# A change to a kernel

A Trainium2 kernel in Tile for eight cores. Each change is traced through the code before it is run; then its result is given, and at the end why.

## The inputs

From the reference program:

~~~python
D_MODEL = 1024
BATCH = 1
SEQ = 1024
DEPTH = 1
GRID_W = 64
CTX_LEN = 256
N_MIXERS = 2
M_HEADS = 4
M_DV = D_MODEL // M_HEADS
M_DK = M_DV // 2
M_CHUNK = 128
M_PROJ = 2 * M_HEADS * M_DK + 2 * M_HEADS * M_DV + 4 * M_HEADS
F_GROUPS = 8
F_GROUP_DIM = D_MODEL // F_GROUPS
FFN_DIM = 2816
CONV_W = 3
EPS = 1e-6
kernel_name = "hybrid_mlstm_fourier_dit_block"
_drawn_inputs = setup_float32
def setup_float32(seed: int = 0) -> dict:
    key = jax.random.key(0)
    ks = jax.random.split(key, 24)
    D, F = D_MODEL, FFN_DIM
    NA = (DEPTH + N_MIXERS - 1) // N_MIXERS
    NB = DEPTH // N_MIXERS
    nrm = jax.random.normal
    x = nrm(ks[0], (BATCH, SEQ, D), jnp.float32)
    c = nrm(ks[1], (BATCH, D), jnp.float32)
    ctx = nrm(ks[2], (BATCH, CTX_LEN, D), jnp.float32)
    c_ctx = nrm(ks[3], (D,), jnp.float32)
    ada_w = nrm(ks[4], (DEPTH, D, 6 * D), jnp.float32) * D ** -0.5
    ada_b = 0.02 * nrm(ks[5], (DEPTH, 6 * D), jnp.float32)
    pre_mix_g = 1.0 + 0.05 * nrm(ks[6], (DEPTH, D), jnp.float32)
    post_mix_g = 1.0 + 0.05 * nrm(ks[7], (DEPTH, D), jnp.float32)
    pre_ffn_g = 1.0 + 0.05 * nrm(ks[8], (DEPTH, D), jnp.float32)
    post_ffn_g = 1.0 + 0.05 * nrm(ks[9], (DEPTH, D), jnp.float32)
    ffn_up_w = nrm(ks[10], (DEPTH, D, 2 * F), jnp.float32) * D ** -0.5
    ffn_conv_w = nrm(ks[11], (DEPTH, CONV_W, F), jnp.float32) * CONV_W ** -0.5
    ffn_conv_b = 0.02 * nrm(ks[12], (DEPTH, F), jnp.float32)
    ffn_down_w = nrm(ks[13], (DEPTH, F, D), jnp.float32) * F ** -0.5
    m_in_w = nrm(ks[14], (NA, D, M_PROJ), jnp.float32) * D ** -0.5
    lin_b = 0.02 * nrm(ks[15], (NA, M_PROJ - 4 * M_HEADS), jnp.float32)
    f_base = jnp.linspace(3.0, 6.0, M_HEADS, dtype=jnp.float32)
    gn = 0.1 * nrm(ks[16], (NA, 4, M_HEADS), jnp.float32)
    gate_b = gn + jnp.stack([jnp.zeros_like(f_base), f_base, jnp.zeros_like(f_base), f_base])[None]
    m_in_b = jnp.concatenate([lin_b, gate_b.reshape(NA, 4 * M_HEADS)], axis=-1)
    m_norm_g = 1.0 + 0.05 * nrm(ks[17], (NA, M_HEADS * M_DV), jnp.float32)
    m_out_w = nrm(ks[18], (NA, M_HEADS * M_DV, D), jnp.float32) * (M_HEADS * M_DV) ** -0.5
    f_out_w = nrm(ks[19], (NB, D, D), jnp.float32) * D ** -0.5
    f_out_b = 0.02 * nrm(ks[20], (NB, D), jnp.float32)
    return {"x": x, "c": c, "ctx": ctx, "c_ctx": c_ctx,
            "ada_w": ada_w, "ada_b": ada_b,
            "pre_mix_g": pre_mix_g, "post_mix_g": post_mix_g,
            "pre_ffn_g": pre_ffn_g, "post_ffn_g": post_ffn_g,
            "ffn_up_w": ffn_up_w, "ffn_conv_w": ffn_conv_w, "ffn_conv_b": ffn_conv_b,
            "ffn_down_w": ffn_down_w,
            "m_in_w": m_in_w, "m_in_b": m_in_b, "m_norm_g": m_norm_g, "m_out_w": m_out_w,
            "f_out_w": f_out_w, "f_out_b": f_out_b}
def setup_float32(seed=0):
    import zlib
    import numpy as np
    out = dict(_drawn_inputs(seed))
    spreads = {}
    factors = {'ffn_conv_b': 7.751}
    for name, (base, spread) in spreads.items():
        noise = np.random.default_rng([zlib.crc32(name.encode()), seed]).standard_normal(out[name].shape)
        drawn = base * np.exp(spread * noise) if base else spread * noise
        out[name] = __import__('jax').numpy.asarray(drawn.astype(out[name].dtype))
    for name, factor in factors.items():
        out[name] = (out[name] * factor).astype(out[name].dtype)
    return out
def setup_inputs():
    return {k: jnp.asarray(v).astype(jnp.bfloat16) for k, v in setup_float32(0).items()}
~~~

## The kernel

This version passes the check below. Parts that the changes do not touch are left out, as marked.

~~~python
import concourse.bass as bass
from concourse import libnrt, mybir
AX = ("core_a", "core_b", "hbm")
BF = mybir.dt.bfloat16
F32 = mybir.dt.float32
ACT = mybir.ActivationFunctionType
ALU = mybir.AluOpType
AXX = mybir.AxisListType.X
EPS = 1e-6
NEG = -1e30
def input_shard_spec():
    return {
        "c": (None, AX),
        "c_ctx": (AX,),
        "ada_w": (None, AX, None),
    }
def kernel(tc, ins, outs):
    nc = tc.nc
    out = outs[0]
    V, S, G, T = nc.vector, nc.scalar, nc.gpsimd, nc.tensor
    ds = bass.ds
    pid = nc.partition_id()
    hd = pid // 2
    par = pid % 2
    partner = hd * 2 + par * (-1) + 1
# ... lines 26 to 29 left out
    ) as psp, tc.psum_pool(name="pacc", bufs=1) as pacc:
        def ps(shape, dtype=F32):
            return psp.tile(shape, dtype, name="ps", tag="ps")
        def st(shape, dtype, name, tag=None):
            return sb.tile(shape, dtype, name=name, tag=tag or name)
        S.preload_act_table_set("natural_log_exp_and_others")
        adaw = st([128, 6144], BF, "adaw")
        nc.sync.dma_start(out=adaw[:, 0:2048], in_=ins["ada_w"][0, :, 0:2048])
        c2 = st([128, 2], BF, "c2")
        S.dma_start(out=c2[:, 0:1], in_=ins["c"][0].unsqueeze(1))
        S.dma_start(out=c2[:, 1:2], in_=ins["c_ctx"][:].unsqueeze(1))
        xx = [st([128, 2, 2, 1024], BF, f"xx{n}", tag=f"w{n}") for n in range(3)]
        xt = [xx[i // 2][:, 0, i % 2] for i in range(6)]
        xs = [xx[i // 2][:, 1, i % 2] for i in range(6)]
        for i in range(4):
            nc.sync.dma_start(
# ... lines 46 to 51 left out
        vr2 = st([88, 128], BF, "vr2")
        def rows(ap):
            return ap.rearrange("(a b) -> a b", b=128)
        S.dma_start(out=vr[0:48, :], in_=rows(ins["ada_b"][0]))
        S.dma_start(out=vr[48:56, :], in_=rows(ins["pre_mix_g"][0]))
        idf = st([128, 128], F32, "idf")
        G.memset(idf[:], 1.0)
        G.affine_select(out=idf[:], in_=idf[:], compare_op=ALU.is_equal, fill=0.0, base=0, pattern=[[-1, 128]], channel_multiplier=1)
        idb = st([128, 128], BF, "idb")
# ... lines 61 to 65 left out
        onesb = st([1, 128], BF, "onesb")
# ... lines 67 to 71 left out
        brow = st([1, 516], BF, "brow")
        b16 = st([1, 16], BF, "b16")
        G.dma_start(out=b16[:], in_=b_in[0:1, 3072:3088])
        G.dma_start(out=brow[:, 0:256], in_=b_in[0:1, ds(hd * 256 + 1024, 256)])
        G.dma_start(out=brow[:, 260:516], in_=b_in[0:1, ds(hd * 256 + 2048, 256)])
        G.dma_start(out=vr[82:83, :], in_=b_in[0:1, ds(hd * 128, 128)])
        G.dma_start(out=vr[83:84, :], in_=b_in[0:1, ds(hd * 128 + 512, 128)])
        for row, name in [(56, "pre_ffn_g"), (64, "post_mix_g"), (72, "post_ffn_g")]:
            S.dma_start(out=vr[row : row + 8, :], in_=rows(ins[name][0]))
        S.dma_start(out=vr[80:82, :], in_=rows(ins["m_norm_g"][0, ds(hd * 256, 256)]))
# ... lines 82 to 85 left out
        msk = st([128, 2, 128], BF, "msk")
        def rsq(o, i, scale):
            G.tensor_scalar(out=o, in0=i, scalar1=scale, scalar2=EPS, op0=ALU.mult, op1=ALU.add)
            G.tensor_tensor(o, o, mhalf[:, 0 : o.shape[1]], op=ALU.pow)
        w3 = w_in[0].rearrange("(k p) n -> p k n", p=128)
        gw16 = st([128, 8, 16], BF, "gw16")
        wkk = st([128, 8, 128], BF, "wkk")
        wq = st([128, 8, 128], BF, "wq")
        wv = st([128, 8, 260], BF, "wv")
        wo = st([128, 8, 256], BF, "wo")
        wout = [st([128, 4, 1024], BF, f"wout{i}", tag=f"w{9 + i}") for i in range(2)]
        xr = st([128, 1024], BF, "xr")
        u3 = ins["ffn_up_w"][0].rearrange("(k p) n -> p k n", p=128)
        d3 = ins["ffn_down_w"][0].rearrange("(f p) n -> p f n", p=128)
        pieces = []
        for g in range(6):
            pieces += [("u", 2 * g)] + ([("u", 2 * g + 1)] if g < 5 else [])
            if g > 0:
                pieces.append(("d", g - 1))
        pieces.append(("d", 5))
        slots = [f"w{i}" for i in (0, 1, 2, 3, 4, 5, 6, 7, 8, 9, 10, 0, 1, 2, 3, 4, 5)]
        fw = {}
        def load(n, gate=None):
            kind, q = pieces[n]
            t = st([128, 4096], BF, f"fw{n}", tag=slots[n])
            if gate is not None:
                V.tensor_copy(t[0:1, 0:1], gate)
                V.tensor_copy(t[0:1, 2048:2049], gate)
            if kind == "u":
                v = t[:].rearrange("p (a k n) -> p a k n", a=2, k=8)
                for a in range(2):
                    nc.sync.dma_start(out=v[:, a], in_=u3[:, :, a * 2816 + q * 256 : a * 2816 + q * 256 + 256])
            else:
                v = t[:].rearrange("p (f n) -> p f n", n=1024)
                for h in range(2 if q < 5 else 1):
                    nc.sync.dma_start(out=v[:, 2 * h : 2 * h + 2], in_=d3[:, 4 * q + 2 * h : 4 * q + 2 * h + 2, :])
            fw[(kind, q)] = v
        adas = st([128, 96], F32, "adas")
        adr1 = st([128, 8, 32], F32, "adr1")
        adr2 = st([128, 8, 64], F32, "adr2")
        mx = st([128, 2], F32, "mx")
        mall = st([128, 8, 2], F32, "mall")
        stx = st([128, 258], BF, "stx")
        stall = st([128, 8, 258], BF, "stall")
        yT = st([128, 2, 512], BF, "yT")
# ... lines 131 to 137 left out
        ) as cc:
            sems = list(cc.sems)
            def bcast(o, i, **kw):
                s = sems.pop(0)
                inc = cc.remote_dma_broadcast_einops(o, i, remote_sem=s, **kw)
                cc.wait_inc(s, inc, acquire=[o])
# ... lines 144 to 148 left out
            V.tensor_tensor(csil[:], c2[:], ce[:], op=ALU.mult)
            pa = ps([128, 32])
            for ct in range(16):
                T.matmul(pa[:, 2 * ct : 2 * ct + 2], lhsT=adaw[:, ct * 128 : (ct + 1) * 128], rhs=csil[:], start=True, stop=True)
            V.tensor_copy(adas[:, 0:32], pa[:, 0:32])
            bcast(adr1[:], adas[:, 0:32], repeat="R p f -> S p R f")
            V.tensor_copy(gw16[0:1, 0, 0:1], adas[0:1, 0:1])
            nc.sync.dma_start(out=gw16[:], in_=w3[:, :, 3072:3088])
            nc.sync.dma_start(out=wv[:, :, 0:256], in_=w3[:, :, ds(hd * 256 + 1024, 256)])
            nc.sync.dma_start(out=wq[:], in_=w3[:, :, ds(hd * 128, 128)])
            nc.sync.dma_start(out=wkk[:], in_=w3[:, :, ds(hd * 128 + 512, 128)])
            nc.sync.dma_start(out=adaw[:, 2048:6144], in_=ins["ada_w"][0, :, 2048:6144])
            nc.sync.dma_start(out=wo[:], in_=w3[:, :, ds(hd * 256 + 2048, 256)])
            G.dma_start(out=vr2[0:66, :], in_=ins["ffn_conv_w"][0].rearrange("j (a b) -> (j a) b", b=128))
            G.dma_start(out=vr2[66:88, :], in_=rows(ins["ffn_conv_b"][0]))
            wo3 = ins["m_out_w"][0].rearrange("(k p) n -> p k n", p=128)
            for i in range(2):
                nc.sync.dma_start(out=wout[i][:], in_=wo3[:, 4 * i : 4 * i + 4, :])
            nc.sync.dma_start(out=xr[0:64, :], in_=x[0, ds(pid * 64, 64), :])
            nc.sync.dma_start(out=xr[64:128, :], in_=x[0, ds(hd * (-128) + par * 64 + 896, 64), :])
            for n in range(3):
                load(n)
            pv = ps([128, 128], BF)
            T.transpose(pv[:], vr[:], idb[:])
            vt = st([128, 128], F32, "vt")
            V.tensor_copy(vt[:], pv[:])
            b16v = b16[:].rearrange("p (g h) -> p g h", h=4)
            V.tensor_copy(brow[:, 256:258].unsqueeze(2), b16v[:, ds(par * 2, 2), ds(hd, 1)])
            V.tensor_copy(brow[:, 258:260].unsqueeze(2), b16v[:, ds(par * (-2) + 2, 2), ds(hd, 1)])
            ss = st([128, 6], F32, "ss")
            rs = st([128, 6], F32, "rs")
            junk = st([128, 1024], BF, "junk")
            junk2 = st([128, 1024], BF, "junk2")
            order = [2, 3, 4, 5, 0, 1]
            for n, i in enumerate(order):
                if n % 2 == 0:
                    S.activation(junk[:], xt[i], ACT.Square, accum_out=ss[:, i : i + 1])
                else:
                    V.scalar_tensor_tensor(junk2[:], in0=xt[i], scalar=1.0, in1=xt[i], op0=ALU.mult, op1=ALU.mult, accum_out=ss[:, i : i + 1])
                    lo = order[n - 1]
                    rsq(rs[:, lo : lo + 2], ss[:, lo : lo + 2], 1.0 / 1024)
            for i in order:
                V.tensor_scalar_mul(xs[i], xt[i], rs[:, i : i + 1])
            ptx = [ps([128, 2, 512], BF) for _ in range(4)]
            for i in range(4):
                for k in range(8):
                    T.transpose(ptx[k // 2][:, k % 2, i * 128 : (i + 1) * 128], xs[2 + i][:, k * 128 : (k + 1) * 128], idb[:])
            ptc = [pacc.tile([128, 4, 256], BF, name="ptc", tag=f"acc{i}") for i in range(2)]
            for i in range(2):
                for k in range(8):
                    T.transpose(ptc[k // 4][:, k % 4, i * 128 : (i + 1) * 128], xs[i][:, k * 128 : (k + 1) * 128], idb[:])
            pb = [ps([128, 260]), ps([128, 256])]
            T.matmul(pb[0][:], lhsT=onesb[:], rhs=brow[:, 0:260], start=True, stop=True)
            T.matmul(pb[1][:], lhsT=onesb[:], rhs=brow[:, 260:516], start=True, stop=True)
            bb = st([128, 516], F32, "bb")
            S.copy(bb[:, 0:260], pb[0][:])
            S.copy(bb[:, 260:516], pb[1][:])
            mod = st([128, 48, 2], F32, "mod")
            V.tensor_reduce(out=mod[:, 0:16, :].rearrange("p a b -> p (a b)"), in_=adr1[:].rearrange("p r f -> p f r"), axis=AXX, op=ALU.add)
            B1 = st([128, 8, 2], F32, "B1")
            A1 = st([128, 8, 2], F32, "A1")
# ... lines 210 to 213 left out
            hxT = st([128, 8, 768], BF, "hxT")
            def affine(o, i, a, b, act):
                if act:
                    S.activation(o, i, ACT.Identity, scale=a, bias=b)
                else:
                    V.tensor_scalar(out=o, in0=i, scalar1=a, scalar2=b, op0=ALU.mult, op1=ALU.add)
            kk = (0, 2, 1, 3, 4, 6, 5, 7)
            for k in kk:
                affine(hxT[:, k, 256:768], ptx[k // 2][:, k % 2, :], A1[:, k, 0:1], B1[:, k, 0:1], k // 2 % 2)
# ... lines 223 to 230 left out
            V.memset(vv[:, :, 256:257], 1.0)
            def vmm(p, i, k):
                T.matmul(p[:], lhsT=hxT[:, k, i * 128 : (i + 1) * 128], rhs=wv[:, k, :], start=(k == 0), stop=(k == 7))
            def vevac(p, i):
                V.tensor_tensor(lz[:, :, i], p[:, 256:258], bb[:, 256:258], op=ALU.add)
                if i >= 2:
                    V.tensor_tensor(lz[:, :, 11 - i], p[:, 258:260], bb[:, 258:260], op=ALU.add)
                V.tensor_tensor(vv[:, i, 0:256], p[:, 0:256], bb[:, 0:256], op=ALU.add)
# ... lines 239 to 254 left out
            def oproj(j):
                p = ps([128, 256])
                for k in range(8):
                    T.matmul(p[:], lhsT=hxT[:, k, 256 + j * 128 : 384 + j * 128], rhs=wo[:, k, :], start=(k == 0), stop=(k == 7))
                V.tensor_tensor(sg[:, j, :], p[:], bb[:, 260:516], op=ALU.add)
                S.activation(sg[:, j, :], sg[:, j, :], ACT.Tanh, scale=0.5)
            lf = st([128, 10], F32, "lf")
            V.scalar_tensor_tensor(lf[:], in0=z, scalar=-1.0, in1=z, op0=ALU.mult, op1=ALU.max)
            S.activation(lf[:], lf[:], ACT.Exp, scale=-1.0)
            ln = S.activation(lf[:], lf[:], ACT.Ln, bias=1.0)
# ... lines 265 to 297 left out
            dm = st([128, 8], F32, "dm")
            def diag(d):
                pd = ps([128, 4, 128])
                for j in range(4):
                    col = 2 + j if d == 0 else 6 + j
                    T.matmul(pd[:, j, :], lhsT=ab[:, col : col + 1].to_broadcast([128, 128]), rhs=idb[:], start=True, stop=False)
                    T.matmul(pd[:, j, :], lhsT=idb[:], rhs=msk[:, 1 - d, :], start=False, stop=True)
                V.tensor_reduce(out=dm[:, 4 * d : 4 * d + 4], in_=pd[:], axis=AXX, op=ALU.max)
# ... lines 306 to 322 left out
            M = st([128, 8], F32, "M")
# ... lines 324 to 334 left out
            pgc = st([128, 2, 8], BF, "pgc")
            pgb = st([128, 2, 1024], BF, "pgb")
            vt2 = st([128, 88], F32, "vt2")
            ng = st([128, 2], F32, "ng")
            pa2 = ps([128, 64])
            for ct in range(32):
                T.matmul(pa2[:, 2 * ct : 2 * ct + 2], lhsT=adaw[:, (16 + ct) * 128 : (17 + ct) * 128], rhs=csil[:], start=True, stop=True)
            S.copy(adas[:, 32:96], pa2[:])
            bcast(adr2[:], adas[:, 32:96], repeat="R p f -> S p R f")
            def ada_cols():
                V.tensor_reduce(out=mod[:, 16:48, :].rearrange("p a b -> p (a b)"), in_=adr2[:].rearrange("p r f -> p f r"), axis=AXX, op=ALU.add)
                V.tensor_tensor(mv[:], mod[:, 16:48, 0], vt[:, 16:48], op=ALU.add)
                V.scalar_tensor_tensor(A2[:], in0=mv[:, 16:24], scalar=1.0, in1=vt[:, 56:64], op0=ALU.add, op1=ALU.mult)
                V.tensor_tensor(pgc[:, 0, :], mv[:, 0:8], vt[:, 64:72], op=ALU.mult)
                V.tensor_tensor(pgc[:, 1, :], mv[:, 24:32], vt[:, 72:80], op=ALU.mult)
                V.tensor_scalar_mul(ng[:], vt[:, 80:82], 0.5)
            def ada_rows():
                for a in range(2):
                    for hf in range(2):
                        p = ps([128, 4, 128])
                        for k in range(4):
                            kx = hf * 4 + k
                            T.matmul(p[:, k, :], lhsT=pgc[:, a, kx : kx + 1].to_broadcast([128, 128]), rhs=idb[:], start=True, stop=True)
                        S.copy(pgb[:, a, hf * 512 : (hf + 1) * 512], p[:].rearrange("p a b -> p (a b)"))
                p = ps([128, 88], BF)
                T.transpose(p[:], vr2[:], idb[0:88, 0:88])
                S.copy(vt2[:], p[:])
            pkk = ps([128, 6, 128], BF)
            for i in range(6):
                T.transpose(pkk[:, i, :], kT[:, i * 128 : (i + 1) * 128], idb[:])
            oproj(0)
            kw = st([128, 6, 128], BF, "kw")
            for i in range(6):
                if i % 2:
                    S.activation(kw[:, i, :], pkk[:, i, :], ACT.Copy, scale=ws[:, i : i + 1])
                else:
                    V.tensor_scalar_mul(kw[:, i, :], pkk[:, i, :], ws[:, i : i + 1])
            oproj(1)
            pc = ps([128, 257])
            for i in range(6):
                T.matmul(pc[:], lhsT=kw[:, i, :], rhs=vv[:, i, :], start=(i == 0), stop=(i == 5))
            V.tensor_copy(stx[:, 0:257], pc[:])
            G.memset(stx[:, 257:258], 0.0)
            bcast(stall[:], stx[:], repeat="R p f -> S p R f")
            for n in range(3, 7):
                load(n, stx[0:1, 0:1])
            Pall = st([128, 10, 512], BF, "Pall", tag="adaw")
            Pn = [Pall[:, i] for i in range(6)]
            Pf = [Pall[:, 6 + i] for i in range(4)]
            def brow_mm(p, j, col, d, masked):
                T.matmul(p[:, j * 128 : (j + 1) * 128], lhsT=Mb[:, col : col + 1].to_broadcast([128, 128]), rhs=nidb[:], start=True, stop=not masked)
                if masked:
                    T.matmul(p[:, j * 128 : (j + 1) * 128], lhsT=idb[:], rhs=msk[:, d, :], start=False, stop=True)
            def score(i):
                pS = ps([128, 512])
                T.matmul(pS[:], lhsT=kT[:, i * 128 : (i + 1) * 128], rhs=qT[:], start=True, stop=True)
                return pS
            def near(i, pS, p):
                lo = max(0, i - 2) * 128
                E = wk.tile([128, 512], F32, name="E", tag="E")
                S.activation(E[:, lo:], p[:, lo:], ACT.Exp, bias=a10[:, i : i + 1])
                V.tensor_tensor(Pn[i][:, lo:], pS[:, lo:], E[:, lo:], op=ALU.mult)
            pbc = ps([128, 512])
            for j in range(4):
                brow_mm(pbc, j, j, 0, False)
            near(0, score(0), pbc)
            near(1, score(1), pbc)
            min_ = st([128, 2], F32, "min_")
            V.tensor_copy(min_[:], mall[:, ds(partner, 1), :].squeeze(1))
            V.tensor_scalar(out=Mb[:, 4:8], in0=M[:, 4:8], scalar1=min_[:, 0:1], scalar2=None, op0=ALU.max)
            mt = st([128, 8], F32, "mt")
            fl = st([128, 8], F32, "fl")
            for o in range(4):
# ... lines 408 to 416 left out
                E = wk.tile([128, 512], F32, name="E", tag="E")
                S.activation(E[:, :hi], p[:, :hi], ACT.Exp, bias=a10[:, 9 - o : 10 - o])
                V.tensor_tensor(Pf[o][:, :hi], pS[:, :hi], E[:, :hi], op=ALU.mult)
                if o == 1:
                    V.tensor_tensor(mt[:], Gs[:, 2:10], Mb[:], op=ALU.add)
                    S.activation(fl[:], mt[:], ACT.Exp, scale=-1.0)
            oproj(2)
            p = ps([128, 512])
            for j in range(4):
                brow_mm(p, j, 7 - j, 1, False)
            E = wk.tile([128, 512], F32, name="E", tag="E")
            S.activation(E[:], p[:], ACT.Exp, bias=min_[:, 0:1])
            qb = st([128, 512], BF, "qb")
            V.tensor_tensor(qb[:], qT[:], E[:], op=ALU.mult)
            oproj(3)
            t1 = st([128, 4, 256], F32, "t1", tag="hxT")
            hs = st([128, 4, 256], F32, "hs", tag="wv")
            hg = st([128, 4, 256], BF, "hg", tag="wo")
            hj = st([128, 256], BF, "hj")
# ... lines 436 to 438 left out
            yb = st([128, 4, 256], BF, "yb")
            Cin = st([128, 258], BF, "Cin")
            pns = []
            for j in range(4):
                p = ps([128, 257])
                for i in range(3 + j):
                    T.matmul(p[:], lhsT=Pn[i][:, j * 128 : (j + 1) * 128], rhs=vv[:, i, :], start=(i == 0), stop=(i == 2 + j))
# ... lines 446 to 449 left out
            V.reciprocal(rn[:, 0:4], rn[:, 0:4])
            for j in range(4):
                S.activation(t1[:, j, :], pns[j][:, 0:256], ACT.Copy, scale=rn[:, j : j + 1])
            ada_cols()
            V.tensor_copy(Cin[:], stall[:, ds(partner, 1), :].squeeze(1))
            pfs = [pacc.tile([128, 257], F32, name="pf", tag=f"acc{i}") for i in range(2)] + [ps([128, 257]) for _ in range(2)]
            js = (3, 2, 1, 0)
            for n, j in enumerate(js):
# ... lines 458 to 462 left out
            for b in range(2):
# ... lines 464 to 470 left out
                for n in (2 * b, 2 * b + 1):
                    j = js[n]
                    V.scalar_tensor_tensor(hs[:, n, :], in0=pfs[n][:, 0:256], scalar=rn[:, 4 + n : 5 + n], in1=t1[:, j, :], op0=ALU.mult, op1=ALU.add)
                    sqi = S.activation(hj[:], hs[:, n, :], ACT.Square, accum_out=hss[:, n : n + 1])
                rsq(hr[:, 2 * b : 2 * b + 2], hss[:, 2 * b : 2 * b + 2], 1.0 / 256)
            with tc.issue_after(sqi.ins):
                S.preload_act_table_set("silu_and_others")
            for n, j in enumerate(js):
                V.scalar_tensor_tensor(hg[:, n, :], in0=sg[:, j, :], scalar=1.0, in1=hs[:, n, :], op0=ALU.add, op1=ALU.mult)
            ada_rows()
            def warm(n, rhs):
                p = ps([128, 512])
                for _ in range(n):
                    T.matmul(p[:], lhsT=idb[:], rhs=rhs, start=True, stop=True)
            warm(6, qb[:])
            py = [ps([128, 512], BF) for _ in range(2)]
            for n, j in enumerate(js):
                if n % 2:
                    S.activation(yb[:, j, :], hg[:, n, :], ACT.Copy, scale=hr[:, n : n + 1])
                else:
                    V.tensor_scalar_mul(yb[:, j, :], hg[:, n, :], hr[:, n : n + 1])
                for ct in range(2):
                    T.transpose(py[ct][:, j * 128 : (j + 1) * 128], yb[:, j, ct * 128 : (ct + 1) * 128], idb[:])
            V.tensor_scalar_mul(yT[:, 0, :], py[0][:], ng[:, 0:1])
            S.activation(yT[:, 1, :], py[1][:], ACT.Copy, scale=ng[:, 1:2])
            bcast(yall[:], yT[:], rearrange="R p c (S t) -> S p c R t")
            for n in range(7, 9):
                load(n, yT[0:1, 0, 0:1])
            warm(8, yT[:, 0, :])
            u = st([128, 1024], F32, "u", tag="hxT")
            x1 = st([128, 1024], F32, "x1", tag="sg")
            sq = st([128, 2], F32, "sq")
            for hf in range(2):
                sl = slice(hf * 512, (hf + 1) * 512)
                p = ps([128, 512])
                n = 0
                for hh in range(4):
                    for ct in range(2):
                        T.matmul(p[:], lhsT=yall[:, ct, 2 * hh : 2 * hh + 2, :].rearrange("p r t -> p (r t)"), rhs=wout[hh // 2][:, (2 * hh + ct) % 4, sl], start=(n == 0), stop=(n == 7))
                        n += 1
                S.activation(junk[:, sl], p[:], ACT.Square, accum_out=sq[:, hf : hf + 1])
                V.tensor_tensor(u[:, sl], p[:], pgb[:, 0, sl], op=ALU.mult)
            for n in range(9, 17):
                load(n)
            warm(16, junk[:, 512:1024])
            r1 = st([128, 1], F32, "r1")
            V.tensor_tensor(r1[:], sq[:, 0:1], sq[:, 1:2], op=ALU.add)
            rsq(r1[:], r1[:], 1.0 / 1024)
            sq2 = st([128, 2], F32, "sq2")
            for hf in range(2):
                sl = slice(hf * 512, (hf + 1) * 512)
                V.scalar_tensor_tensor(x1[:, sl], in0=u[:, sl], scalar=r1[:], in1=xr[:, sl], op0=ALU.mult, op1=ALU.add)
                S.activation(junk[:, sl], x1[:, sl], ACT.Square, accum_out=sq2[:, hf : hf + 1])
            r2 = st([128, 1], F32, "r2")
            V.tensor_tensor(r2[:], sq2[:, 0:1], sq2[:, 1:2], op=ALU.add)
            rsq(r2[:], r2[:], 1.0 / 1024)
            xn = st([128, 1024], BF, "xn", tag="junk2")
            hx2T = st([128, 8, 128], BF, "hx2T")
            for hf in range(2):
                sl = slice(hf * 512, (hf + 1) * 512)
# ... lines 531 to 536 left out
                    T.transpose(ph[:, k, :], xn[:, (4 * hf + k) * 128 : (4 * hf + k + 1) * 128], idb[:])
                for k in range(4):
                    kx = 4 * hf + k
                    affine(hx2T[:, kx, :], ph[:, k, :], A2[:, kx : kx + 1], mv[:, 8 + kx : 9 + kx], hf)
            actT = st([128, 22, 128], BF, "actT")
            acc = [pacc.tile([128, 512], F32, name="acc", tag=f"acc{i}") for i in range(2)]
            def up(g):
                nf_ = 4 if g < 5 else 2
                pg_ = ps([128, 4, 2, 64])
                pu = ps([128, 4, 128])
                for f in range(nf_):
                    w = fw[("u", (4 * g + f) // 2)]
                    fs = slice((f % 2) * 128, (f % 2) * 128 + 128)
                    for a, o in ((1, pg_[:, f].rearrange("p r t -> p (r t)")), (0, pu[:, f])):
                        for k in range(8):
                            T.matmul(o, lhsT=w[:, a, k, fs], rhs=hx2T[:, k, :], start=(k == 0), stop=(k == 7))
                tg = wk.tile([128, 4, 2, 64], F32, name="tg", tag="E")
                for f in range(nf_):
                    ft = 4 * g + f
                    S.activation(tg[:, f], pg_[:, f], ACT.Identity, scale=vt2[:, 22 + ft : 23 + ft], bias=vt2[:, 66 + ft : 67 + ft])
                for f in range(nf_):
                    ft = 4 * g + f
                    V.scalar_tensor_tensor(tg[:, f, :, 1:64], in0=pg_[:, f, :, 0:63], scalar=vt2[:, ft : ft + 1], in1=tg[:, f, :, 1:64], op0=ALU.mult, op1=ALU.add)
                    V.scalar_tensor_tensor(tg[:, f, :, 0:63], in0=pg_[:, f, :, 1:64], scalar=vt2[:, 44 + ft : 45 + ft], in1=tg[:, f, :, 0:63], op0=ALU.mult, op1=ALU.add)
                sv = wk.tile([128, 4, 128], F32, name="sv", tag="E")
                S.activation(sv[:, 0:nf_], tg[:, 0:nf_].rearrange("p f r t -> p f (r t)"), ACT.Silu)
                V.tensor_tensor(actT[:, 4 * g : 4 * g + nf_, :], sv[:, 0:nf_], pu[:, 0:nf_], op=ALU.mult)
            def down(g):
                for f in range(4 if g < 5 else 2):
                    ft = 4 * g + f
                    for hf in range(2):
                        T.matmul(acc[hf][:], lhsT=actT[:, ft, :], rhs=fw[("d", g)][:, f, hf * 512 : (hf + 1) * 512], start=(ft == 0), stop=(ft == 21))
            up(0)
            for g in range(1, 6):
                up(g)
                down(g - 1)
            down(5)
            sq3 = st([128, 2], F32, "sq3")
            r3 = st([128, 1], F32, "r3")
# ... lines 576 to 611 left out
~~~

## The check

Each version is built for the chip and then run in the instruction-level simulator with its race detector on. The run must end, and the outputs must be finite and agree with the reference within bounds. A version can fail by a data race, a semaphore race, a deadlock, NaN or inf, wrong values, a read of memory that it has not written, or a refusal by the build. The simulator fills memory that was never written with NaN and refuses most reads of bytes that still belong to an earlier tile. Tile gives a tile its slot at its first write; tiles of one tag take their slots in the order in which the code first writes them, while other ready work may be reordered; a deadlock over slots is found when the kernel is built.

## Change 1, to the kernel above

~~~diff
--- before.py
+++ after.py
@@ -33,11 +33,15 @@
         def st(shape, dtype, name, tag=None):
             return sb.tile(shape, dtype, name=name, tag=tag or name)
         S.preload_act_table_set("natural_log_exp_and_others")
+        sync_dep = mybir.DependencyInfo(mybir.DependencyClass.Sync, mybir.DependencyReason.DATA)
+        def after(ins_, first):
+            tc.add_manual_dep(ins_.ins, first.ins.name, sync_dep, reason="hold")
+            return ins_
+        c2 = st([128, 2], BF, "c2")
+        nc.sync.dma_start(out=c2[:, 0:1], in_=ins["c"][0].unsqueeze(1))
+        nc.sync.dma_start(out=c2[:, 1:2], in_=ins["c_ctx"][:].unsqueeze(1))
         adaw = st([128, 6144], BF, "adaw")
         nc.sync.dma_start(out=adaw[:, 0:2048], in_=ins["ada_w"][0, :, 0:2048])
-        c2 = st([128, 2], BF, "c2")
-        S.dma_start(out=c2[:, 0:1], in_=ins["c"][0].unsqueeze(1))
-        S.dma_start(out=c2[:, 1:2], in_=ins["c_ctx"][:].unsqueeze(1))
         xx = [st([128, 2, 2, 1024], BF, f"xx{n}", tag=f"w{n}") for n in range(3)]
         xt = [xx[i // 2][:, 0, i % 2] for i in range(6)]
         xs = [xx[i // 2][:, 1, i % 2] for i in range(6)]
@@ -87,6 +91,11 @@
         def rsq(o, i, scale):
             G.tensor_scalar(out=o, in0=i, scalar1=scale, scalar2=EPS, op0=ALU.mult, op1=ALU.add)
             G.tensor_tensor(o, o, mhalf[:, 0 : o.shape[1]], op=ALU.pow)
+        epsc = st([128, 1], F32, "epsc")
+        V.memset(epsc[:], EPS)
+        def rsa(o, i, scale):
+            S.activation(o, i, ACT.Ln, scale=scale, bias=epsc[:])
+            return S.activation(o, o, ACT.Exp, scale=-0.5)
         w3 = w_in[0].rearrange("(k p) n -> p k n", p=128)
         gw16 = st([128, 8, 16], BF, "gw16")
         wkk = st([128, 8, 128], BF, "wkk")
@@ -97,28 +106,27 @@
         xr = st([128, 1024], BF, "xr")
         u3 = ins["ffn_up_w"][0].rearrange("(k p) n -> p k n", p=128)
         d3 = ins["ffn_down_w"][0].rearrange("(f p) n -> p f n", p=128)
-        pieces = []
-        for g in range(6):
-            pieces += [("u", 2 * g)] + ([("u", 2 * g + 1)] if g < 5 else [])
-            if g > 0:
-                pieces.append(("d", g - 1))
-        pieces.append(("d", 5))
+        pieces = [("u", q) for q in range(6)] + [("d", 0)]
+        for g in (3, 4):
+            pieces += [("u", 2 * g), ("u", 2 * g + 1), ("d", g - 2)]
+        pieces += [("u", 10), ("d", 3), ("d", 4), ("d", 5)]
         slots = [f"w{i}" for i in (0, 1, 2, 3, 4, 5, 6, 7, 8, 9, 10, 0, 1, 2, 3, 4, 5)]
         fw = {}
         def load(n, gate=None):
             kind, q = pieces[n]
             t = st([128, 4096], BF, f"fw{n}", tag=slots[n])
-            if gate is not None:
-                V.tensor_copy(t[0:1, 0:1], gate)
-                V.tensor_copy(t[0:1, 2048:2049], gate)
             if kind == "u":
                 v = t[:].rearrange("p (a k n) -> p a k n", a=2, k=8)
-                for a in range(2):
-                    nc.sync.dma_start(out=v[:, a], in_=u3[:, :, a * 2816 + q * 256 : a * 2816 + q * 256 + 256])
+                d = [nc.sync.dma_start(out=v[:, a], in_=u3[:, :, a * 2816 + q * 256 : a * 2816 + q * 256 + 256]) for a in range(2)]
             else:
                 v = t[:].rearrange("p (f n) -> p f n", n=1024)
-                for h in range(2 if q < 5 else 1):
+                d = [
                     nc.sync.dma_start(out=v[:, 2 * h : 2 * h + 2], in_=d3[:, 4 * q + 2 * h : 4 * q + 2 * h + 2, :])
+                    for h in range(2 if q < 5 else 1)
+                ]
+            if gate is not None:
+                for i in d:
+                    after(i, gate)
             fw[(kind, q)] = v
         adas = st([128, 96], F32, "adas")
         adr1 = st([128, 8, 32], F32, "adr1")
@@ -150,31 +158,40 @@
             pa = ps([128, 32])
             for ct in range(16):
                 T.matmul(pa[:, 2 * ct : 2 * ct + 2], lhsT=adaw[:, ct * 128 : (ct + 1) * 128], rhs=csil[:], start=True, stop=True)
-            V.tensor_copy(adas[:, 0:32], pa[:, 0:32])
+            ad1 = V.tensor_copy(adas[:, 0:32], pa[:, 0:32])
             bcast(adr1[:], adas[:, 0:32], repeat="R p f -> S p R f")
-            V.tensor_copy(gw16[0:1, 0, 0:1], adas[0:1, 0:1])
-            nc.sync.dma_start(out=gw16[:], in_=w3[:, :, 3072:3088])
-            nc.sync.dma_start(out=wv[:, :, 0:256], in_=w3[:, :, ds(hd * 256 + 1024, 256)])
-            nc.sync.dma_start(out=wq[:], in_=w3[:, :, ds(hd * 128, 128)])
-            nc.sync.dma_start(out=wkk[:], in_=w3[:, :, ds(hd * 128 + 512, 128)])
-            nc.sync.dma_start(out=adaw[:, 2048:6144], in_=ins["ada_w"][0, :, 2048:6144])
-            nc.sync.dma_start(out=wo[:], in_=w3[:, :, ds(hd * 256 + 2048, 256)])
-            G.dma_start(out=vr2[0:66, :], in_=ins["ffn_conv_w"][0].rearrange("j (a b) -> (j a) b", b=128))
-            G.dma_start(out=vr2[66:88, :], in_=rows(ins["ffn_conv_b"][0]))
+            def held(**kw):
+                after(nc.sync.dma_start(**kw), ad1)
+            held(out=gw16[:], in_=w3[:, :, 3072:3088])
+            held(out=wv[:, :, 0:256], in_=w3[:, :, ds(hd * 256 + 1024, 256)])
+            held(out=wq[:], in_=w3[:, :, ds(hd * 128, 128)])
+            held(out=wkk[:], in_=w3[:, :, ds(hd * 128 + 512, 128)])
+            held(out=wo[:], in_=w3[:, :, ds(hd * 256 + 2048, 256)])
+            held(out=adaw[:, 2048:6144], in_=ins["ada_w"][0, :, 2048:6144])
+            held(out=vr2[0:66, :], in_=ins["ffn_conv_w"][0].rearrange("j (a b) -> (j a) b", b=128))
+            held(out=vr2[66:88, :], in_=rows(ins["ffn_conv_b"][0]))
             wo3 = ins["m_out_w"][0].rearrange("(k p) n -> p k n", p=128)
             for i in range(2):
-                nc.sync.dma_start(out=wout[i][:], in_=wo3[:, 4 * i : 4 * i + 4, :])
-            nc.sync.dma_start(out=xr[0:64, :], in_=x[0, ds(pid * 64, 64), :])
-            nc.sync.dma_start(out=xr[64:128, :], in_=x[0, ds(hd * (-128) + par * 64 + 896, 64), :])
+                held(out=wout[i][:], in_=wo3[:, 4 * i : 4 * i + 4, :])
+            held(out=xr[0:64, :], in_=x[0, ds(pid * 64, 64), :])
+            held(out=xr[64:128, :], in_=x[0, ds(hd * (-128) + par * 64 + 896, 64), :])
             for n in range(3):
-                load(n)
+                load(n, ad1)
             pv = ps([128, 128], BF)
             T.transpose(pv[:], vr[:], idb[:])
             vt = st([128, 128], F32, "vt")
             V.tensor_copy(vt[:], pv[:])
+            ng = st([128, 2], F32, "ng")
+            V.tensor_scalar_mul(ng[:], vt[:, 80:82], 0.5)
             b16v = b16[:].rearrange("p (g h) -> p g h", h=4)
             V.tensor_copy(brow[:, 256:258].unsqueeze(2), b16v[:, ds(par * 2, 2), ds(hd, 1)])
             V.tensor_copy(brow[:, 258:260].unsqueeze(2), b16v[:, ds(par * (-2) + 2, 2), ds(hd, 1)])
+            pb = [ps([128, 260]), ps([128, 256])]
+            T.matmul(pb[0][:], lhsT=onesb[:], rhs=brow[:, 0:260], start=True, stop=True)
+            T.matmul(pb[1][:], lhsT=onesb[:], rhs=brow[:, 260:516], start=True, stop=True)
+            bb = st([128, 516], F32, "bb")
+            S.copy(bb[:, 0:260], pb[0][:])
+            S.copy(bb[:, 260:516], pb[1][:])
             ss = st([128, 6], F32, "ss")
             rs = st([128, 6], F32, "rs")
             junk = st([128, 1024], BF, "junk")
@@ -186,9 +203,12 @@
                 else:
                     V.scalar_tensor_tensor(junk2[:], in0=xt[i], scalar=1.0, in1=xt[i], op0=ALU.mult, op1=ALU.mult, accum_out=ss[:, i : i + 1])
                     lo = order[n - 1]
-                    rsq(rs[:, lo : lo + 2], ss[:, lo : lo + 2], 1.0 / 1024)
-            for i in order:
-                V.tensor_scalar_mul(xs[i], xt[i], rs[:, i : i + 1])
+                    rsa(rs[:, lo : lo + 2], ss[:, lo : lo + 2], 1.0 / 1024)
+                    for q in (lo, lo + 1):
+                        if lo == 0:
+                            S.activation(xs[q], xt[q], ACT.Copy, scale=rs[:, q : q + 1])
+                        else:
+                            V.tensor_scalar_mul(xs[q], xt[q], rs[:, q : q + 1])
             ptx = [ps([128, 2, 512], BF) for _ in range(4)]
             for i in range(4):
                 for k in range(8):
@@ -197,12 +217,6 @@
             for i in range(2):
                 for k in range(8):
                     T.transpose(ptc[k // 4][:, k % 4, i * 128 : (i + 1) * 128], xs[i][:, k * 128 : (k + 1) * 128], idb[:])
-            pb = [ps([128, 260]), ps([128, 256])]
-            T.matmul(pb[0][:], lhsT=onesb[:], rhs=brow[:, 0:260], start=True, stop=True)
-            T.matmul(pb[1][:], lhsT=onesb[:], rhs=brow[:, 260:516], start=True, stop=True)
-            bb = st([128, 516], F32, "bb")
-            S.copy(bb[:, 0:260], pb[0][:])
-            S.copy(bb[:, 260:516], pb[1][:])
             mod = st([128, 48, 2], F32, "mod")
             V.tensor_reduce(out=mod[:, 0:16, :].rearrange("p a b -> p (a b)"), in_=adr1[:].rearrange("p r f -> p f r"), axis=AXX, op=ALU.add)
             B1 = st([128, 8, 2], F32, "B1")
@@ -214,9 +228,9 @@
             hxT = st([128, 8, 768], BF, "hxT")
             def affine(o, i, a, b, act):
                 if act:
-                    S.activation(o, i, ACT.Identity, scale=a, bias=b)
+                    return S.activation(o, i, ACT.Identity, scale=a, bias=b)
                 else:
-                    V.tensor_scalar(out=o, in0=i, scalar1=a, scalar2=b, op0=ALU.mult, op1=ALU.add)
+                    return V.tensor_scalar(out=o, in0=i, scalar1=a, scalar2=b, op0=ALU.mult, op1=ALU.add)
             kk = (0, 2, 1, 3, 4, 6, 5, 7)
             for k in kk:
                 affine(hxT[:, k, 256:768], ptx[k // 2][:, k % 2, :], A1[:, k, 0:1], B1[:, k, 0:1], k // 2 % 2)
@@ -257,7 +271,7 @@
                 for k in range(8):
                     T.matmul(p[:], lhsT=hxT[:, k, 256 + j * 128 : 384 + j * 128], rhs=wo[:, k, :], start=(k == 0), stop=(k == 7))
                 V.tensor_tensor(sg[:, j, :], p[:], bb[:, 260:516], op=ALU.add)
-                S.activation(sg[:, j, :], sg[:, j, :], ACT.Tanh, scale=0.5)
+                return S.activation(sg[:, j, :], sg[:, j, :], ACT.Tanh, scale=0.5)
             lf = st([128, 10], F32, "lf")
             V.scalar_tensor_tensor(lf[:], in0=z, scalar=-1.0, in1=z, op0=ALU.mult, op1=ALU.max)
             S.activation(lf[:], lf[:], ACT.Exp, scale=-1.0)
@@ -335,19 +349,12 @@
             pgc = st([128, 2, 8], BF, "pgc")
             pgb = st([128, 2, 1024], BF, "pgb")
             vt2 = st([128, 88], F32, "vt2")
-            ng = st([128, 2], F32, "ng")
-            pa2 = ps([128, 64])
-            for ct in range(32):
-                T.matmul(pa2[:, 2 * ct : 2 * ct + 2], lhsT=adaw[:, (16 + ct) * 128 : (17 + ct) * 128], rhs=csil[:], start=True, stop=True)
-            S.copy(adas[:, 32:96], pa2[:])
-            bcast(adr2[:], adas[:, 32:96], repeat="R p f -> S p R f")
             def ada_cols():
                 V.tensor_reduce(out=mod[:, 16:48, :].rearrange("p a b -> p (a b)"), in_=adr2[:].rearrange("p r f -> p f r"), axis=AXX, op=ALU.add)
                 V.tensor_tensor(mv[:], mod[:, 16:48, 0], vt[:, 16:48], op=ALU.add)
                 V.scalar_tensor_tensor(A2[:], in0=mv[:, 16:24], scalar=1.0, in1=vt[:, 56:64], op0=ALU.add, op1=ALU.mult)
                 V.tensor_tensor(pgc[:, 0, :], mv[:, 0:8], vt[:, 64:72], op=ALU.mult)
                 V.tensor_tensor(pgc[:, 1, :], mv[:, 24:32], vt[:, 72:80], op=ALU.mult)
-                V.tensor_scalar_mul(ng[:], vt[:, 80:82], 0.5)
             def ada_rows():
                 for a in range(2):
                     for hf in range(2):
@@ -359,25 +366,6 @@
                 p = ps([128, 88], BF)
                 T.transpose(p[:], vr2[:], idb[0:88, 0:88])
                 S.copy(vt2[:], p[:])
-            pkk = ps([128, 6, 128], BF)
-            for i in range(6):
-                T.transpose(pkk[:, i, :], kT[:, i * 128 : (i + 1) * 128], idb[:])
-            oproj(0)
-            kw = st([128, 6, 128], BF, "kw")
-            for i in range(6):
-                if i % 2:
-                    S.activation(kw[:, i, :], pkk[:, i, :], ACT.Copy, scale=ws[:, i : i + 1])
-                else:
-                    V.tensor_scalar_mul(kw[:, i, :], pkk[:, i, :], ws[:, i : i + 1])
-            oproj(1)
-            pc = ps([128, 257])
-            for i in range(6):
-                T.matmul(pc[:], lhsT=kw[:, i, :], rhs=vv[:, i, :], start=(i == 0), stop=(i == 5))
-            V.tensor_copy(stx[:, 0:257], pc[:])
-            G.memset(stx[:, 257:258], 0.0)
-            bcast(stall[:], stx[:], repeat="R p f -> S p R f")
-            for n in range(3, 7):
-                load(n, stx[0:1, 0:1])
             Pall = st([128, 10, 512], BF, "Pall", tag="adaw")
             Pn = [Pall[:, i] for i in range(6)]
             Pf = [Pall[:, 6 + i] for i in range(4)]
@@ -399,6 +387,29 @@
                 brow_mm(pbc, j, j, 0, False)
             near(0, score(0), pbc)
             near(1, score(1), pbc)
+            pkk = ps([128, 6, 128], BF)
+            for i in range(6):
+                T.transpose(pkk[:, i, :], kT[:, i * 128 : (i + 1) * 128], idb[:])
+            kw = st([128, 6, 128], BF, "kw")
+            for i in range(6):
+                if i % 2:
+                    S.activation(kw[:, i, :], pkk[:, i, :], ACT.Copy, scale=ws[:, i : i + 1])
+                else:
+                    V.tensor_scalar_mul(kw[:, i, :], pkk[:, i, :], ws[:, i : i + 1])
+            pa2 = ps([128, 64])
+            for ct in range(32):
+                T.matmul(pa2[:, 2 * ct : 2 * ct + 2], lhsT=adaw[:, (16 + ct) * 128 : (17 + ct) * 128], rhs=csil[:], start=True, stop=True)
+            S.copy(adas[:, 32:96], pa2[:])
+            bcast(adr2[:], adas[:, 32:96], repeat="R p f -> S p R f")
+            oproj(0)
+            pc = ps([128, 257])
+            for i in range(6):
+                T.matmul(pc[:], lhsT=kw[:, i, :], rhs=vv[:, i, :], start=(i == 0), stop=(i == 5))
+            sx = V.tensor_copy(stx[:, 0:257], pc[:])
+            G.memset(stx[:, 257:258], 0.0)
+            bcast(stall[:], stx[:], repeat="R p f -> S p R f")
+            for n in range(3, 7):
+                load(n, sx)
             min_ = st([128, 2], F32, "min_")
             V.tensor_copy(min_[:], mall[:, ds(partner, 1), :].squeeze(1))
             V.tensor_scalar(out=Mb[:, 4:8], in0=M[:, 4:8], scalar1=min_[:, 0:1], scalar2=None, op0=ALU.max)
@@ -417,10 +428,11 @@
                 E = wk.tile([128, 512], F32, name="E", tag="E")
                 S.activation(E[:, :hi], p[:, :hi], ACT.Exp, bias=a10[:, 9 - o : 10 - o])
                 V.tensor_tensor(Pf[o][:, :hi], pS[:, :hi], E[:, :hi], op=ALU.mult)
+                if o in (1, 2):
+                    oproj(o)
                 if o == 1:
                     V.tensor_tensor(mt[:], Gs[:, 2:10], Mb[:], op=ALU.add)
                     S.activation(fl[:], mt[:], ACT.Exp, scale=-1.0)
-            oproj(2)
             p = ps([128, 512])
             for j in range(4):
                 brow_mm(p, j, 7 - j, 1, False)
@@ -428,7 +440,9 @@
             S.activation(E[:], p[:], ACT.Exp, bias=min_[:, 0:1])
             qb = st([128, 512], BF, "qb")
             V.tensor_tensor(qb[:], qT[:], E[:], op=ALU.mult)
-            oproj(3)
+            th = oproj(3)
+            with tc.issue_after(th.ins):
+                S.preload_act_table_set("natural_log_exp_and_others")
             t1 = st([128, 4, 256], F32, "t1", tag="hxT")
             hs = st([128, 4, 256], F32, "hs", tag="wv")
             hg = st([128, 4, 256], BF, "hg", tag="wo")
@@ -439,6 +453,7 @@
             yb = st([128, 4, 256], BF, "yb")
             Cin = st([128, 258], BF, "Cin")
             pns = []
+            V.tensor_copy(Cin[:], stall[:, ds(partner, 1), :].squeeze(1))
             for j in range(4):
                 p = ps([128, 257])
                 for i in range(3 + j):
@@ -450,8 +465,6 @@
             V.reciprocal(rn[:, 0:4], rn[:, 0:4])
             for j in range(4):
                 S.activation(t1[:, j, :], pns[j][:, 0:256], ACT.Copy, scale=rn[:, j : j + 1])
-            ada_cols()
-            V.tensor_copy(Cin[:], stall[:, ds(partner, 1), :].squeeze(1))
             pfs = [pacc.tile([128, 257], F32, name="pf", tag=f"acc{i}") for i in range(2)] + [ps([128, 257]) for _ in range(2)]
             js = (3, 2, 1, 0)
             for n, j in enumerate(js):
@@ -472,12 +485,9 @@
                     j = js[n]
                     V.scalar_tensor_tensor(hs[:, n, :], in0=pfs[n][:, 0:256], scalar=rn[:, 4 + n : 5 + n], in1=t1[:, j, :], op0=ALU.mult, op1=ALU.add)
                     sqi = S.activation(hj[:], hs[:, n, :], ACT.Square, accum_out=hss[:, n : n + 1])
-                rsq(hr[:, 2 * b : 2 * b + 2], hss[:, 2 * b : 2 * b + 2], 1.0 / 256)
-            with tc.issue_after(sqi.ins):
-                S.preload_act_table_set("silu_and_others")
+                rsa(hr[:, 2 * b : 2 * b + 2], hss[:, 2 * b : 2 * b + 2], 1.0 / 256)
             for n, j in enumerate(js):
                 V.scalar_tensor_tensor(hg[:, n, :], in0=sg[:, j, :], scalar=1.0, in1=hs[:, n, :], op0=ALU.add, op1=ALU.mult)
-            ada_rows()
             def warm(n, rhs):
                 p = ps([128, 512])
                 for _ in range(n):
@@ -491,39 +501,48 @@
                     V.tensor_scalar_mul(yb[:, j, :], hg[:, n, :], hr[:, n : n + 1])
                 for ct in range(2):
                     T.transpose(py[ct][:, j * 128 : (j + 1) * 128], yb[:, j, ct * 128 : (ct + 1) * 128], idb[:])
-            V.tensor_scalar_mul(yT[:, 0, :], py[0][:], ng[:, 0:1])
+            yi = V.tensor_scalar_mul(yT[:, 0, :], py[0][:], ng[:, 0:1])
             S.activation(yT[:, 1, :], py[1][:], ACT.Copy, scale=ng[:, 1:2])
             bcast(yall[:], yT[:], rearrange="R p c (S t) -> S p c R t")
             for n in range(7, 9):
-                load(n, yT[0:1, 0, 0:1])
-            warm(8, yT[:, 0, :])
+                load(n, yi)
+            ada_cols()
+            ada_rows()
+            warm(7, yT[:, 0, :])
             u = st([128, 1024], F32, "u", tag="hxT")
             x1 = st([128, 1024], F32, "x1", tag="sg")
-            sq = st([128, 2], F32, "sq")
+            cuts = (slice(0, 512), slice(512, 896), slice(896, 1024))
+            sq = st([128, 4, 3], F32, "sq")
+            V.memset(sq[:], 0.0)
             for hf in range(2):
-                sl = slice(hf * 512, (hf + 1) * 512)
-                p = ps([128, 512])
+                S.activation(junk[:, 0:512], xr[:, hf * 512 : hf * 512 + 512], ACT.Square, accum_out=sq[:, 3, hf : hf + 1])
+            for c, sl in enumerate(cuts):
+                w = sl.stop - sl.start
+                p = ps([128, w])
                 n = 0
                 for hh in range(4):
                     for ct in range(2):
                         T.matmul(p[:], lhsT=yall[:, ct, 2 * hh : 2 * hh + 2, :].rearrange("p r t -> p (r t)"), rhs=wout[hh // 2][:, (2 * hh + ct) % 4, sl], start=(n == 0), stop=(n == 7))
                         n += 1
-                S.activation(junk[:, sl], p[:], ACT.Square, accum_out=sq[:, hf : hf + 1])
+                S.activation(junk[:, sl], p[:], ACT.Square, accum_out=sq[:, 0, c : c + 1])
                 V.tensor_tensor(u[:, sl], p[:], pgb[:, 0, sl], op=ALU.mult)
+                S.activation(junk[:, sl], u[:, sl], ACT.Square, accum_out=sq[:, 1, c : c + 1])
+                V.scalar_tensor_tensor(junk2[:, sl], in0=u[:, sl], scalar=2.0, in1=xr[:, sl], op0=ALU.mult, op1=ALU.mult, accum_out=sq[:, 2, c : c + 1])
             for n in range(9, 17):
                 load(n)
-            warm(16, junk[:, 512:1024])
+            warm(13, yT[:, 1, :])
+            sm = st([128, 4], F32, "sm")
+            V.tensor_reduce(out=sm[:], in_=sq[:], axis=AXX, op=ALU.add)
             r1 = st([128, 1], F32, "r1")
-            V.tensor_tensor(r1[:], sq[:, 0:1], sq[:, 1:2], op=ALU.add)
-            rsq(r1[:], r1[:], 1.0 / 1024)
-            sq2 = st([128, 2], F32, "sq2")
+            rsa(r1[:], sm[:, 0:1], 1.0 / 1024)
+            r2 = st([128, 1], F32, "r2")
+            V.scalar_tensor_tensor(r2[:], in0=sm[:, 1:2], scalar=r1[:], in1=sm[:, 2:3], op0=ALU.mult, op1=ALU.add)
+            V.scalar_tensor_tensor(r2[:], in0=r2[:], scalar=r1[:], in1=sm[:, 3:4], op0=ALU.mult, op1=ALU.add)
+            V.tensor_scalar_max(r2[:], r2[:], 0.0)
+            rsa(r2[:], r2[:], 1.0 / 1024)
             for hf in range(2):
                 sl = slice(hf * 512, (hf + 1) * 512)
                 V.scalar_tensor_tensor(x1[:, sl], in0=u[:, sl], scalar=r1[:], in1=xr[:, sl], op0=ALU.mult, op1=ALU.add)
-                S.activation(junk[:, sl], x1[:, sl], ACT.Square, accum_out=sq2[:, hf : hf + 1])
-            r2 = st([128, 1], F32, "r2")
-            V.tensor_tensor(r2[:], sq2[:, 0:1], sq2[:, 1:2], op=ALU.add)
-            rsq(r2[:], r2[:], 1.0 / 1024)
             xn = st([128, 1024], BF, "xn", tag="junk2")
             hx2T = st([128, 8, 128], BF, "hx2T")
             for hf in range(2):
@@ -537,7 +556,9 @@
                     T.transpose(ph[:, k, :], xn[:, (4 * hf + k) * 128 : (4 * hf + k + 1) * 128], idb[:])
                 for k in range(4):
                     kx = 4 * hf + k
-                    affine(hx2T[:, kx, :], ph[:, k, :], A2[:, kx : kx + 1], mv[:, 8 + kx : 9 + kx], hf)
+                    af = affine(hx2T[:, kx, :], ph[:, k, :], A2[:, kx : kx + 1], mv[:, 8 + kx : 9 + kx], hf)
+            with tc.issue_after(af.ins):
+                S.preload_act_table_set("silu_and_others")
             actT = st([128, 22, 128], BF, "actT")
             acc = [pacc.tile([128, 512], F32, name="acc", tag=f"acc{i}") for i in range(2)]
             def up(g):
@@ -567,9 +588,11 @@
                     for hf in range(2):
                         T.matmul(acc[hf][:], lhsT=actT[:, ft, :], rhs=fw[("d", g)][:, f, hf * 512 : (hf + 1) * 512], start=(ft == 0), stop=(ft == 21))
             up(0)
-            for g in range(1, 6):
+            up(1)
+            for g in range(2, 6):
                 up(g)
-                down(g - 1)
+                down(g - 2)
+            down(4)
             down(5)
             sq3 = st([128, 2], F32, "sq3")
             r3 = st([128, 1], F32, "r3")
~~~

### Trace

1. The diff in order.
- `after` adds a Sync dependency; the `c2` loads move to the sync queue.
- `rsa` (Ln then Exp) and `epsc` are new.
- `pieces` is reordered; `load` loses its gating copies and takes an instruction as gate.
- Weight loads become `held` on `ad1`; the `vr2` loads move from G to sync.
- `ng` and `pb`/`bb` move earlier; row scaling uses `rsa`.
- `affine` and `oproj` return instructions.
- `pa2`, `pkk`, `kw`, `pc` and two broadcasts move below `near(0)`, `near(1)`.
- `oproj(1)`, `oproj(2)` enter the `o` loop; a table preload follows `oproj(3)`.
- `Cin`, `ada_cols`, `ada_rows` move; `hr` uses `rsa`.
- The output projection is cut 512/384/128, with `sq` [128,4,3] and an expanded norm.
- The silu preload moves; `down` lags `up` by two.

2. `after`: `tc.add_manual_dep(ins_.ins, first.ins.name, ...)`. Which end waits? `issue_after` is described as an edge to the given instruction from each later one, so the first argument is the waiter: the DMA waits for `ad1`. `ad1` needs `csil` and `adaw[:, 0:2048]`, whose loads are not held. No loop arises.

3. Do the lost gating copies leave bytes unwritten? `V.tensor_copy(t[0:1, 0:1], gate)` wrote bytes the DMA then overwrote. `gw16` likewise is fully written by its DMA. For kind "u", two DMAs cover a=0,1, 2048 columns each, 4096 in all. For "d" with q=5, one DMA fills f=0,1, and `down(5)` reads f=0,1 only. Covered.

4. Pieces: 0..5 = u0..u5, 6=d0, 7=u6, 8=u7, 9=d1, 10=u8, 11=u9, 12=d2, 13=u10, 14=d3, 15=d4, 16=d5: 17 entries for 17 slots. First trip: `up(0)` reads u0,u1 (w0,w1) and `up(1)` reads u2,u3. Middle: `up(4)` reads u8 (w10) and u9 (w0, second use), which needs u0 released by `up(0)`. `down(2)` needs d2 in w1, released by u1. Last: u10 waits u2, d3 waits u3, d4 waits u4, d5 waits u5, all read by `up(2)` at the latest. w9 and w10 wait for `wout`, read by the projection. Each wait points at work that comes earlier than the waiting piece's own reader, though for u9, d2, u10, d3, d4 and d5 it comes later in code order than the load. `down` runs 0..3 inside the loop (g=2..5), then 4 and 5, so `start` at ft=0 and `stop` at ft=21 stay first and last.

5. The largest suspicion: `Pall` has `tag="adaw"`, and `near(0)` writes it before, in code order, `pa2` reads `adaw[:, (16 + ct) * 128 ...]`. Does the slot wait form a cycle? `Pall`'s first write waits until adaw's last reader, matmul ct=31, is done. That matmul needs the held DMA, `csil` and a `ps` slot. In order, the `ps` tiles are `pbc`, `pS` for 0, `pS` for 1, `pkk`, `pa2`: the fifth. The two `pS` tiles stay held by the blocked multiplies; `pbc` frees after both Exps; `pkk` frees through `kw`, which does not touch `Pall`. The pool size is left out, but the pns phase holds four tiles while `pfs` takes two more, which is consistent with six banks beside `acc0` and `acc1`. Even were `E` single-slot, so that `pbc` stayed held, five tiles fit in six. Other ready work may be reordered, so the `kw` operations and `pa2` pass the blocked V multiply. The same shape exists in `load(0)`: w0 is first written there, in code order, ahead of the `xt` reads of `xx0`. There the DMA waits for the readers; here the multiply waits for the matmuls. No cycle is visible in the printed lines.

6. Can `Pall` overwrite adaw too early? The release depends on all accessors, so the write is ordered after ct=31. Sizes are 10240 against 12288 bytes.

7. Broadcasts: the printed ones pop adr1, adr2, stall, yall in the same relative order on every core; the left-out one for `mall` sits before both moved ones. `stx[:, 0:257]` and column 257 are written before the stall broadcast, and `adas[:, 32:96]` before adr2's. Each receives into its own tag. `Cin` copies stall after `cc.wait_inc`.

8. Early `pb`: `brow[:, 256:260]` is filled by two V copies directly before, the rest by DMA. `bb` is ready before `vevac` and `oproj`. `ng` reads `vt[:, 80:82]` just after `vt` is written, from vr rows 80–81, m_norm_g.

9. `rsa`: Ln(scale·s + eps), then Exp(-0.5·) gives the inverse square root. `epsc` [128,1] F32 is memset before any call. The Trainium skill allows a per-partition pointer bias and scale on ScalarE and puts exp and ln together in one set; its 400-ULP exp budget is small against bf16. Row order: n=1,3,5 give lo=2,4,0, so all six `xs` are written; lo=0 uses an ACT Copy with a pointer scale, the same form as `kw`.

10. `sg`: j=0 by `oproj(0)`, 1 and 2 in the loop, 3 after it; each once, before `hg`. `t1` under hxT waits for `oproj(3)`'s matmuls, which do not need `t1`. Nothing turns back.

11. Norm algebra: x1 = u·r1 + xr, so Σx1² = r1²Σu² + r1Σ2u·xr + Σxr². Code: `r2 = sm[1]*r1 + sm[2]`, then `*r1 + sm[3]`. Match. The `sq` rows: row 3 fills hf=0,1 and column 2 remains 0 from the memset; rows 0..2 fill c=0..2. Cuts 0:512, 512:896, 896:1024 cover 1024, each output at most 512 fp32, one bank. `V.tensor_scalar_max` keeps the Ln argument at or above eps. x1 is still formed before `xn`, in lines partly left out.

12. Are `ada_cols` and `ada_rows` early enough? `pgb` is written before `u` reads it, `vt2` before `up(0)`, `A2`/`mv` before `affine`. `ada_rows` reads `pgc` from `ada_cols` one line above. Their `ps` tiles are each freed by an S.copy.

13. `xn` on tag junk2 waits for the last `junk2` writer, c=2; nothing after it touches junk2 in the printed lines. `warm` reads `yT`, written in both halves. `af` is an ACT instruction for hf=1, so `issue_after` orders the silu preload on the proper engine. New space is a few small columns.

14. Weighing: the riskiest access is `Pall` taking adaw's slot while `pa2` still has to read it. It closes because `T.matmul(pa2[:, 2 * ct : 2 * ct + 2], lhsT=adaw[...], rhs=csil[:])` depends on nothing that needs `Pall`, and its PSUM tile is at most fifth in line. The remaining doubt is the left-out pool sizes. The forecast is a pass.

Verdict before the run: it passes the check (chance of passing: 84 in 100).

### Result

The version passed the check.

## Why change 1 passed

A near version read memory that it had not written, or went out of bounds:

~~~text
concourse.bass_interp.WorkerFailure: Worker process crashed during simulation: 1 (exit code 1), 2 (exit code 1), 5 (exit code 1), 7 (exit code 1), 8 (exit code 1)
Worker 1 raised RuntimeError: Attempt to read data for sbuf tensor ng_539 (id: 85) accessed memory that's uninitialized
(The other workers' errors are in this exception's `raised`, and on stderr.)
~~~

From that version to this one:

~~~diff
--- before.py
+++ after.py
@@ -182,4 +182,6 @@
             vt = st([128, 128], F32, "vt")
             V.tensor_copy(vt[:], pv[:])
+            ng = st([128, 2], F32, "ng")
+            V.tensor_scalar_mul(ng[:], vt[:, 80:82], 0.5)
             b16v = b16[:].rearrange("p (g h) -> p g h", h=4)
             V.tensor_copy(brow[:, 256:258].unsqueeze(2), b16v[:, ds(par * 2, 2), ds(hd, 1)])
@@ -348,5 +350,4 @@
             pgb = st([128, 2, 1024], BF, "pgb")
             vt2 = st([128, 88], F32, "vt2")
-            ng = st([128, 2], F32, "ng")
             def ada_cols():
                 V.tensor_reduce(out=mod[:, 16:48, :].rearrange("p a b -> p (a b)"), in_=adr2[:].rearrange("p r f -> p f r"), axis=AXX, op=ALU.add)
@@ -355,5 +356,4 @@
                 V.tensor_tensor(pgc[:, 0, :], mv[:, 0:8], vt[:, 64:72], op=ALU.mult)
                 V.tensor_tensor(pgc[:, 1, :], mv[:, 24:32], vt[:, 72:80], op=ALU.mult)
-                V.tensor_scalar_mul(ng[:], vt[:, 80:82], 0.5)
             def ada_rows():
                 for a in range(2):
~~~

The place most easily broken is the scale operand of `yT`. The change calls `ada_cols()` only after `yi = V.tensor_scalar_mul(yT[:, 0, :], py[0][:], ng[:, 0:1])` and `S.activation(yT[:, 1, :], py[1][:], ACT.Copy, scale=ng[:, 1:2])`. In the kernel before the change, `ada_cols()` ran before both reads, so the write of `ng` inside it came first.

In the near version `V.tensor_scalar_mul(ng[:], vt[:, 80:82], 0.5)` still sat inside `ada_cols`. When the two reads were traced, nothing had written `ng`. Tile draws a read-after-write edge only from a write already traced, so no wait could help. The message names the tensor, `ng_539`, as uninitialized; it does not name the reading instruction, which is likely one of these two.

This version writes `ng` right after `V.tensor_copy(vt[:], pv[:])`, its only input, and far ahead of both readers. `ada_cols` no longer touches it. The other results of `ada_cols` (`pgc`, `A2`, `mv`) are read only after its new call: by `ada_rows`, the next call, and by the later `affine`.

The deciding rule, that unwritten bytes must as a rule not be read, is the check's and appears in the message; the order comes from the code. Neither version was run on a chip.

The trace in hindsight. The forecast was right. Step 8 decided it, showing `ng` written from `vt[:, 80:82]` just after `vt`. It did not go on to the two `yT` reads that now precede `ada_cols()`, and step 12's list of consumers leaves `ng` out, so the real risk closed only on the producer's side. Step 14 ranked `Pall` over `adaw` riskiest; the pass settles that neither that slot nor the PSUM slots deadlock here.

Step 5's six banks and step 7's place for the `mall` broadcast rested on left-out lines. Step 2's direction of `add_manual_dep` was inferred; the pass shows no failure from it but does not by itself prove which end waits.

To carry over. When a helper call such as `ada_cols()` is moved later, list every buffer its body writes and check each reader between the old and new call sites. A small operand like `ng`, read outside the helper's main consumers, must have its write ahead of that reader in the code.
